# A change to a kernel

A Trainium2 kernel in raw Bass. Each change is traced through the code before it is run; then its result is given, and at the end why.

## The inputs

From the reference program:

~~~python
D_MODEL = 1024
BATCH = 1
SEQ = 512
DEPTH = 1
DEC_BATCH = 8
DEC_SEQ = 1
PAST_LEN = 1024
PAGE_SIZE = 128
MIX_WIDTH = D_MODEL
MLA_WIDTH = D_MODEL // 2
POOL_WIDTH = MIX_WIDTH - MLA_WIDTH
MLA_HEADS = 4
V_HEAD = MLA_WIDTH // MLA_HEADS
QK_NOPE = 128
QK_ROPE = 64
Q_LORA = 384
KV_LORA = 256
MLA_SCALE = (QK_NOPE + QK_ROPE) ** -0.5
Q_BLOCK = 128
POOL_WINDOWS = (2, 4, 8, 16)
POOL_GROUPS = len(POOL_WINDOWS)
POOL_GROUP_W = POOL_WIDTH // POOL_GROUPS
POOL_STATE = max(POOL_WINDOWS) - 1
N_MEM = 256
MEM_HEADS = 4
MEM_HEAD_DIM = D_MODEL // MEM_HEADS
MEM_SCALE = MEM_HEAD_DIM ** -0.5
D_FF = -(-8 * D_MODEL // (3 * 256)) * 256
IN_WIDTH = Q_LORA + KV_LORA + QK_ROPE + POOL_WIDTH
ROPE_THETA = 10000.0
EPS = 1e-6
kernel_name = "hymba_mla_pool_memxattn_step"
~~~

The reference program's inputs, by name, type and shape:

~~~text
x_prompt: float32 [1, 512, 1024]
x_sample: float32 [8, 1, 1024]
mem_prompt: float32 [1, 256, 1024]
cache_kv_latent: float32 [1, 80, 128, 256]
cache_k_rope: float32 [1, 80, 128, 64]
cache_pool: float32 [1, 8, 15, 512]
cache_mem_k: float32 [1, 8, 256, 4, 256]
cache_mem_v: float32 [1, 8, 256, 4, 256]
page_table: int32 [8, 8]
norm_mix: float32 [1, 1024]
w_in: float32 [1, 1024, 1216]
q_norm: float32 [1, 384]
w_uq: float32 [1, 384, 768]
kv_norm: float32 [1, 256]
w_uk: float32 [1, 256, 4, 128]
w_uv: float32 [1, 256, 4, 128]
w_pool: float32 [1, 4, 128, 128]
pool_scale: float32 [1, 512]
w_out: float32 [1, 1024, 1024]
norm_x: float32 [1, 1024]
mem_norm: float32 [1, 1024]
w_xq: float32 [1, 1024, 1024]
w_mk: float32 [1, 1024, 1024]
w_mv: float32 [1, 1024, 1024]
w_xo: float32 [1, 1024, 1024]
norm_ffn: float32 [1, 1024]
w_gate: float32 [1, 1024, 2816]
w_up: float32 [1, 1024, 2816]
w_down: float32 [1, 2816, 1024]
norm_final: float32 [1024]
~~~

## The kernel

This version passes the check below. Parts that the changes do not touch are left out, as marked.

~~~python
from contextlib import ExitStack
import numpy as np
import concourse.bass as bass
from concourse import mybir
F32 = mybir.dt.float32
F32R = mybir.dt.float32r
I32 = mybir.dt.int32
U32 = mybir.dt.uint32
ALU = mybir.AluOpType
ACT = mybir.ActivationFunctionType
AX = mybir.AxisListType.X
P = 128
D = 1024
KD = D // P
TP = 512
NB = 8
T = TP + NB
TH = T // 2
HALF = [(0, TH), (TH, T)]
PROMPT = [(0, TH), (TH, TP)]
# ... lines 21 to 43 left out
RING = 7
IN_TILES = [("ckv", 0), ("ckv", 1), ("krx",), ("up", 3), ("up", 2), ("up", 1), ("up", 0), ("cq", 0), ("cq", 1), ("cq", 2)]
S_IN = 0
S_UK = S_IN + 10
S_POOL = S_UK + 1
S_UQ = S_POOL + 1
S_UV = S_UQ + 3
S_OUT0 = S_UV + 1
# ... lines 52 to 57 stand in the diff
MEM_TILES = ([("mm", j) for j in range(4)] + [("mv", 0, i) for i in (0, 1)] + [("mm", 4), ("mm", 5)] +
             [("mv", 1, i) for i in (0, 1)] + [("mm", 6), ("mm", 7)] + [("mv", h, i) for h in (2, 3) for i in (0, 1)])
S_MEM = S_XQ + KD
S_XO = S_MEM + len(MEM_TILES)
S_FFN = S_XO + KD
# ... lines 63 to 75 left out
        self.at = {k: n for n, k in enumerate(keys)}
# ... lines 77 to 81 left out
def bank_order():
# ... lines 83 to 131 left out
    for m in range(KD):
        o += [("xq", m, f) for f in (0, 1)]
# ... lines 134 to 156 left out
def val_order():
# ... lines 158 to 176 left out
    for b in range(1, NB):
        if b in ADDED:
            o += [("xo1", ADDED[b], 0)]
        o += [("turned", b)]
    o += [("bias",), ("own_p",), ("spread_p",), ("xo1", 4, 0), ("rows",), ("xo1", 5, 0)]
    for n, m in enumerate(OUT_ORDER):
        o += [("xo1", m, f) for f in (0, 1) if f or m >= NFIRST]
# ... lines 184 to 199 left out
def split_order():
# ... lines 201 to 211 left out
    o += [("pv", NH - 1), ("ot",), ("uvs",)]
    for n, m in enumerate(OUT_ORDER):
        o += [("xo1", m, f) for f in (0, 1)]
        if n == MT_AT:
# ... lines 216 to 222 stand in the diff
    o += [("xo2", m, f) for m in range(KD) for f in (0, 1)]
    o += [("h", j, f) for j in range(NF) for f in (0, 1)]
# ... lines 225 to 231 stand in the diff
BY_REST = ("kn", "un", "v")
BY_LOW = ("ot", "py", "pt", "uvs", "mt", "xq", "mv", "cpt", "cpv", "cot")
BY_VALUE = {
    "ssq": lambda norm, *f: ("ms", norm) + f,
    "gain": lambda: ("gT",), "gain2": lambda: ("gT2",), "xs": lambda: ("xs1",), "bc": lambda: ("bc",), "bk": lambda: ("c", 1, 0), "cp": lambda: ("cpT",),
    "in": in_value, "qls": lambda: ("qls",),
    "o": lambda m, f: ("xo1", m, f), "xo": lambda m, f: ("xo2", m, f),
# ... lines 239 to 241 left out
def build(nc, a, consts, outs):
    (y_p, y_s, o_kvp, o_krp, o_poolp, o_mk, o_mv, o_kvs, o_krs, o_pools) = outs
    BANK, VAL, SPLIT = Order(bank_order()), Order(val_order()), Order(split_order())
    REST = Order(rest_order())
    ctx = ExitStack()
    with ctx:
        base = -(-nc.sbuf_base // 64) * 64
        RB = T * 4
        where = {"at": base}
        def take(n):
            at = where["at"]
            where["at"] = at + -(-n // 32) * 32
            assert where["at"] <= nc.sbuf_usable_end, where["at"]
            return at
        def at(name, shape, dt, offset):
            return nc.alloc_sbuf_tensor_at(name, [P] + shape, dt, offset=offset)
        def keep(name, shape, dt=F32):
            return at(name, shape, dt, take(4 * int(np.prod(shape))))
        xT = keep("xT", [KD, T])
        wraw = keep("wraw", [RAW, 1024])
# ... lines 262 to 268 stand in the diff
        row_in_page = small[:, 4 * 16:4 * 16 + 1]
        is_sample = small[:, 4 * 16 + 1:]
        ones = keep("ones", [P])
        fold = keep("fold", [SQ])
        gT = keep("gT", [64])
        o_rstd = where["at"]
# ... lines 275 to 277 left out
        sq = keep("sq", [TH])
        o_tmp = where["at"]
        tmp = keep("tmp", [4, TH])
# ... lines 281 to 307 left out
        g0 = where["at"]
        g1 = nc.sbuf_usable_end
        where["at"] = g0
# ... lines 311 to 316 left out
        o_keys = where["at"]
        kk = keep("kk", [TP], F32R)
        kl = keep("kl", [2, TP], F32R)
        o_wuk = where["at"]
# ... lines 321 to 363 left out
        o_pool = where["at"]
# ... lines 365 to 386 left out
        g_end = where["at"]
        where["at"] = g0
        q_hi = keep("q_hi", [KD, TP], F32R)
        q_lo = keep("q_lo", [KD, TP], F32R)
# ... lines 391 to 408 left out
        sqx = at("sqx", [TH], F32, o_tmp + 2048)
# ... lines 410 to 417 left out
        accx = at("accx", [T], F32, where["at"])
        Pv_pad = keep("Pv_pad", [NB * (VW + 1) + SQ])
        co_nat = keep("co_nat", [MD])
        qcs = keep("qcs", [KD, NB])
        q_by = [at(f"q_by{i}", [2, MD], F32, o) for i, o in enumerate((o_rstd + 2048, o_rstd + 4096, o_tmp, take(2048)))]
        q_rows = nc.dram_tensor("q_rows", [NH, NB, MD], F32, kind="Internal").ap()
        where["at"] = a0
        h_hi = keep("h_hi", [NF, T], F32R)
        h_lo = keep("h_lo", [NF, T], F32R)
        gate = keep("gate", [2, TH])
        sig = keep("sig", [2, TH])
        upv = keep("upv", [2, TH])
        hv = keep("hv", [2, TH])
# ... lines 431 to 436 left out
        ps = ctx.enter_context(nc.psum_tensor("ps", [P, 8, 512], F32))
        accO = ps[:, RING]
        accS = ps[:, RING, KVL:KVL + TPP * SQ]
        def sem(name):
            return ctx.enter_context(nc.semaphore(name))
        bank_full = [sem(f"bank_full{i}") for i in range(RING)]
        bank_free = [sem(f"bank_free{i}") for i in range(RING)]
# ... lines 444 to 448 left out
        rest_hi, rest_left, rest_lo = sem("rest_hi"), sem("rest_left"), sem("rest_lo")
# ... lines 450 to 463 left out
        fold_set = sem("fold_set")
        part_set = sem("part_set")
        folded = sem("folded")
        q_zero = sem("q_zero")
# ... lines 468 to 473 stand in the diff
        pv_done = sem("pv_done")
        inv_made = sem("inv_made")
        inv_placed = sem("inv_placed")
        pad_set = sem("pad_set")
# ... lines 478 to 483 left out
        s_summed = sem("s_summed")
        v_used = sem("v_used")
        vpad_set = sem("vpad_set")
        co_set = sem("co_set")
        mem_sq = sem("mem_sq")
        s_exp, c_exp = sem("s_exp"), sem("c_exp")
        sig_set = sem("sig_set")
        qcs_set = sem("qcs_set")
        q_out = [sem(f"q_out{h}") for h in range(NH)]
        q_in = [sem(f"q_in{i}") for i in range(QBUF)]
        q_spent = sem("q_spent")
        stored = sem("stored")
        kv_st = [sem(f"kv_st{i}") for i in (0, 1)]
        y_st = sem("y_st")
        g_row_in = sem("g_row_in")
# ... lines 499 to 508 left out
        def full(eng, key):
            n = BANK[key]
            eng.wait_ge(bank_full[n % RING], n // RING + 1)
            return ps[:, n % RING]
        own_frees = [0] * RING
        free_count = {}
        for n, key in enumerate(bank_order()):
            if key[0] not in BY_LOW + BY_REST and key[0] not in BY_VALUE and key[0] not in ("sc", "xt"):
                own_frees[n % RING] += 1
                free_count[key] = own_frees[n % RING]
        def copied(eng, c):
            if c % 2:
                eng.wait_ge(hi, SPLIT["x1", c] + 1)
            else:
                eng.wait_ge(val, VAL["x1", c] + 1)
# ... lines 524 to 529 stand in the diff
                eng.wait_ge(rest_lo, REST[key] + 1)
            elif key[0] in BY_VALUE:
                eng.wait_ge(val, VAL[BY_VALUE[key[0]](*key[1:])] + 1)
            elif key[0] == "sc":
                eng.wait_ge(part_set, key[1] + 1)
            else:
                eng.wait_ge(bank_free[BANK[key] % RING], free_count[key])
        def frees(ins, key):
            assert key in free_count
            ins.then_inc(bank_free[BANK[key] % RING], 1)
        w_in, w_uq, w_uv = a["w_in"][0], a["w_uq"][0], a["w_uv"][0]
        def columns(w, c0, k0=0, k1=KD, n=P):
# ... lines 542 to 546 left out
        for c0 in in_cols:
# ... lines 548 to 566 left out
        for key in MEM_TILES:
# ... lines 568 to 584 left out
        def used(eng, s):
            if s >= S_DOWN:
                m, part = divmod(s - S_DOWN, 3)
                if part == 2:
                    full(eng, ("d", m, 1))
                else:
                    eng.wait_ge(down_used, 2 * m + part + 1)
            elif s >= S_FFN:
                j, i = divmod(s - S_FFN, 2)
                full(eng, ("gu"[i], j, 1))
            elif s >= S_XO:
                full(eng, ("xo", s - S_XO, 1))
            elif s >= S_MEM:
                key = MEM_TILES[s - S_MEM]
                if key[0] == "mv" and key[2] == 0:
                    eng.wait_ge(mv_half, key[1] + 1)
                else:
                    full(eng, key[0:2])
            elif s >= S_XQ:
                full(eng, ("xq", s - S_XQ, 1))
            elif s >= S_OUT:
                full(eng, ("o", OUT_ORDER[s - S_OUT], 1))
            elif S_OUT0 <= s < S_UVS:
                full(eng, ("o", s - S_OUT0, 0))
            elif s >= S_UK:
                full(eng, {S_UQ: ("ur", 1, 1), S_UQ + 1: ("un", 1, 1), S_UQ + 2: ("un", 3, 1), S_UK: ("kn", NH - 1),
                           S_POOL: ("py", 0, 1), S_UV: ("v", 3), S_UVS: ("uvs",)}[s])
            else:
                full(eng, ("in", s - S_IN, 1))
# ... lines 614 to 616 left out
        def w(s, k, c0=0, n=P):
# ... lines 618 to 623 left out
        def spent(eng, g, i):
            eng.wait_ge(q_spent, 2 * g + i + 1)
        def cached(eng, n):
            eng.wait_ge((k_in + v_in)[n], 16)
# ... lines 628 to 630 left out
        def store_y(eng, t):
            n = rows_of(t)
            dst = y_p[0, t * P:(t + 1) * P, :] if t < 4 else y_s.rearrange("b t d -> (b t) d")
            eng.dma_start(dst, x_rows[0:n, t, :]).then_inc(y_st, 16)
        block = ctx.enter_context(nc.Block())
        @block.sync
        def _(sp):
# ... lines 638 to 644 left out
            sp.dma_start(ident[:, :], consts[:, 0:P]).then_inc(ident_in, 16)
# ... lines 646 to 673 left out
            for s in range(S_OUT + 3, S_XQ + 2):
# ... lines 675 to 678 left out
                elif s < S_OUT + 8:
                    load_kv(s - S_OUT - 5)
            full(sp, ("o", KD - 1, 1))
            for b in range(3, 7):
                load_kv(b)
                load_w(S_XQ + b - 1)
            for s in range(S_XQ + 6, S_MEM + 2):
                load_w(s)
            for i in range(2, len(MEM_TILES) + 2):
                load_w(S_MEM + i)
                if i == 3:
                    full(sp, ("xq", KD - 1, 1))
# ... lines 691 to 694 left out
                elif i in (9, 10, 11):
                    spent(sp, 8, 1)
                    load_kv(NB + i - 8)
                elif i in (12, 13):
                    full(sp, ("cs", 1, 1))
                    load_kv(NB + i - 8)
                elif i in (14, 15):
# ... lines 702 to 716 left out
        def _(gp):
# ... lines 718 to 806 left out
            for n, (h, i) in enumerate(units()):
# ... lines 808 to 813 left out
                elif i == 2:
                    gp.wait_ge(rest_left, REST["v", 3] + 1)
                else:
                    full(gp, ("rotq", 1, 1))
                gp.tensor_scalar(inv_diag[i][:, :], ident[:, :], stat[:, 3, i:i + 1], 0.0, ALU.mult, ALU.add).then_inc(inv_placed, 1)
# ... lines 819 to 825 left out
            gp.wait_ge(val, VAL["xo1", OUT_ORDER[-1], 1] + 1)
# ... lines 827 to 843 left out
        def _(act):
            splits = [0]
            def split_w(s):
# ... lines 847 to 851 left out
                for c0, c1 in pieces(s):
                    act.activation(whi[:, s % SPL, c0:c1], wraw[:, s % RAW, c0:c1], ACT.Copy).then_inc(w_hi, 1)
            def high(key, dst, src, scale=1.0):
                assert SPLIT[key] == splits[0], key
                splits[0] += 1
                act.activation(dst, src, ACT.Copy, scale=scale).then_inc(hi, 1)
# ... lines 858 to 908 left out
            def turned_weights():
# ... lines 910 to 912 left out
                act.activation(copies[:, :, :, :], ident[:, :].rearrange("p (k x) -> p k x", x=SQ).unsqueeze(2)
                               .to_broadcast([P, P // SQ, P // SQ, SQ]), ACT.Copy).then_inc(copies_made, 1)
                act.activation(ident_r[:, :], ident[:, :], ACT.Copy).then_inc(mask_made, 1)
                act.activation(mask_r[:, :], mask[:, :], ACT.Copy, scale=1e-8).then_inc(mask_made, 1)
                act.activation(minus_r[:, :], ident[:, :], ACT.Copy, scale=-1.0).then_inc(mask_made, 1)
            def gained(m):
                for f, (c0, c1) in enumerate(HALF):
                    after(("cq", m, f))
                    high(("cq", m, f), cqg_hi[:, m, c0:c1], cq[:, m, c0:c1], gain(G_Q + m))
            def pooled(g):
                act.wait_ge(pm_made, 4 - g)
                high(("pm", g), pm_hi[g], pm[(3 - g) % 2][:, :], 1.0 / WINDOWS[g])
            rests = [0]
            def rest_high(key, dst, src):
                assert REST[key] == rests[0]
                rests[0] += 1
                act.activation(dst, src, ACT.Copy).then_inc(rest_hi, 1)
            def rest_low(key, dst, src):
                act.wait_ge(rest_left, REST[key] + 1)
                act.activation(dst, src, ACT.Copy).then_inc(rest_lo, 1)
            def keys_high(h):
                rest_high(("kn", h), kn_hi[:, h, :], full(act, ("kn", h)))
            def keys_low(h):
                rest_low(("kn", h), kn_lo[:, h, :], full(act, ("kn", h)))
            def query_high(h, f):
                c0, c1 = PROMPT[f]
                b = full(act, ("un", h, f))
                if f:
                    act.activation(qs[:, h, :], b[:, TH - NB:TH], ACT.Copy).then_inc(qs_raw, 1)
                rest_high(("un", h, f), A_hi[:, h, c0:c1], b[:, 0:c1 - c0])
            def query_low(h, f):
                c0, c1 = PROMPT[f]
                rest_low(("un", h, f), A_lo[:, h, c0:c1], full(act, ("un", h, f))[:, 0:c1 - c0])
            def value_high(t):
                rest_high(("v", t), v_hi[:, t, :], full(act, ("v", t)))
            def value_low(t):
                rest_low(("v", t), v_lo[:, t, :], full(act, ("v", t)))
            def pool_out(g, f):
                c0, c1 = HALF[f]
                high(("py", g, f), A_hi[:, 4 + g, c0:c1], full(act, ("py", g, f))[:, 0:TH], gain(G_PS + g))
            def rotary_raw(p):
                for f, (c0, c1) in enumerate(HALF):
                    stage(("ur", p, f), qx[:, p, c0:c1], full(act, ("ur", p, f))[:, 0:TH])
            def rotary_high(g):
                for f, (c0, c1) in enumerate(PROMPT):
                    after(("qr", g, f))
                    act.activation(qr[0:RP, 2 * g, c0:c1], qx[0:RP, g, c0:c1], ACT.Copy)
                    high(("qr", g, f), qr[RP:P, 2 * g + 1, c0:c1], qx[RP:P, g, c0:c1])
            for m in range(10):
# ... lines 962 to 964 left out
                if m == 4:
                    for f, (c0, c1) in enumerate(PROMPT):
                        after(("kr", f))
                        high(("kr", f), kk[:, c0:c1], kr[:, c0:c1])
                    roots("nkv", n1)
                if m == 6:
                    for r in (0, 1):
                        after(("c", r, 0))
                        high(("c", r), cT_hi[:, r, :], cT[:, r, 0:TP])
# ... lines 974 to 1022 left out
            query_low(0, 0)
            query_high(1, 0)
            query_low(0, 1)
            rotary_high(0)
            query_high(1, 1)
            query_low(1, 0)
            split_w(S_OUT0)
            query_high(2, 0)
            query_low(1, 1)
            query_high(2, 1)
            query_low(2, 0)
            rotary_high(1)
            query_high(3, 0)
            query_low(2, 1)
            query_high(3, 1)
            query_low(3, 0)
            split_w(S_OUT0 + 1)
            value_high(0)
            query_low(3, 1)
# ... lines 1042 to 1046 left out
            def exps(n):
# ... lines 1048 to 1050 left out
                frees(act.activation(prob[i][:, :], b[:, 0:(i + 1) * P], ACT.Exp, bias=stat[:, 1, i:i + 1],
                                     scale=q_scale[:, i:i + 1], accum_out=stat[:, 2, i:i + 1]), ("s", h, i))
            def attended(h):
                act.wait_ge(pv_done, h + 1)
                high(("pv", h), A_hi[:, h, 0:TP], accO)
# ... lines 1056 to 1060 left out
            for i in range(P // SQ):
                group = slice(SQ * i, SQ * (i + 1))
                ins = act.activation(q_diag_by[group, :, i, :], x[group, 0:NK * NB * NH].rearrange("p (x h) -> p x h", h=NH), ACT.Copy)
# ... lines 1064 to 1067 left out
            for n, (h, i) in enumerate(us):
# ... lines 1069 to 1071 left out
                for k0, k1, r in most:
                    act.activation(PT_hi[h % 2][:, r, :], turned[:, k0:k1, :], ACT.Copy)
                high(("pt", h, i), PT_hi[h % 2][:, rows, :], turned[:, j0:j1, :])
# ... lines 1075 to 1082 left out
            for b in range(NB):
# ... lines 1084 to 1086 left out
                act.activation(S_part[b % 2][:, :], x[:, 0:TPP * SQ], ACT.Copy).then_inc(part_set, 1)
# ... lines 1088 to 1094 left out
            act.activation(S[:, :, :].rearrange("p j t -> p (j t)"), accS, ACT.Exp, bias=srow[:, 5:6], scale=MLA_SCALE,
                           accum_out=srow[:, 6:7]).then_inc(s_exp, 1)
            act.activation(srow[0:SQ, 8:9], srow[0:SQ, 7:8], ACT.Exp, bias=srow[0:SQ, 5:6], scale=MLA_SCALE).then_inc(s_exp, 1)
            high(("ot",), ols_hi[:, :, :, :], full(act, ("ot",))[:, 0:2 * SQ].rearrange("p (r b h) -> p r h b", r=2, b=NB))
            split_w(S_OUT)
            high(("uvs",), A_hi[:, 0:NH, TP:T], full(act, ("uvs",))[:, 0:NH * NB].rearrange("p (h b) -> p h b", h=NH))
            split_w(S_OUT + 1)
            for n, m in enumerate(OUT_ORDER):
# ... lines 1103 to 1107 left out
                for f, (c0, c1) in enumerate(HALF):
                    after(("xo1", m, f))
                    high(("xo1", m, f), B_hi[:, m, c0:c1], xT[:, m, c0:c1], gain(G_X + m))
                if n == MT_AT - 2:
                    roots("mem", mem_ss[:, 2:4])
                if n == MT_AT:
                    for k in range(4):
# ... lines 1115 to 1126 stand in the diff
                    roots("nx", rx[:, 0:4])
            stores = [0]
            def store(dst, h):
                i = stores[0] % 2
                stores[0] += 1
# ... lines 1132 to 1138 left out
            def key_tile(j):
# ... lines 1140 to 1148 left out
                high(("mm", j), mk_hi[:, j // 2 % 2, j % 2, :], kv_T[:, j % 4, :])
# ... lines 1150 to 1154 left out
            def value_tile(h):
# ... lines 1156 to 1160 left out
                act.activation(dst, b, ACT.Copy).then_inc(v_staged, 1)
# ... lines 1162 to 1165 left out
                high(("mv", h), mv_hi[:, h % 2, :, :], b)
                act.wait_ge(v_staged, h + 1)
                store(o_mv, h)
            def cexps(h):
# ... lines 1170 to 1172 left out
                for ip in (0, 1):
                    b = full(act, ("cs", h, ip))
                    for i in (0, 1):
                        c = 2 * ip + i
                        ins = act.activation(Pc[:, h % 2, ip, i, :], b[:, i * NMEM:(i + 1) * NMEM], ACT.Exp,
                                             bias=cstat[:, 1, h % 2, c:c + 1], scale=x_scale[:, 0, c:c + 1],
                                             accum_out=cstat[:, 2, h % 2, c:c + 1])
                    frees(ins, ("cs", h, ip))
            def turned(h):
                for mb in (0, 1):
# ... lines 1183 to 1187 left out
                    high(("cpt", h, mb), PTc_hi[:, mb, :], b)
            def mixed(h):
                if h < 2:
                    spent(act, 8, 1)
                else:
# ... lines 1193 to 1198 stand in the diff
                key_tile(j)
            split_next(("mv", 0, 0))
            cexps(0)
            key_rows(0)
# ... lines 1203 to 1205 left out
            act.activation(Pcs[:, :, :, :], Dc[:, :, :, :], ACT.Exp, scale=MEM_SCALE).then_inc(c_exp, 1)
# ... lines 1207 to 1226 left out
            act.activation(co_nat[:, :], accO[:, 0:MD], ACT.Copy).then_inc(co_set, 1)
            high(("cot",), by_chunk(A_hi), by_row(full(act, ("cot",))))
# ... lines 1229 to 1231 left out
            for m in range(KD):
                split_w(S_XO + m + 2)
                for f, (c0, c1) in enumerate(HALF):
                    after(("xo2", m, f))
                    high(("xo2", m, f), B_hi[:, m, c0:c1], xT[:, m, c0:c1], gain(G_FFN + m))
            for j in range(NF):
# ... lines 1238 to 1244 left out
                for f, (c0, c1) in enumerate(HALF):
                    after(("h", j, f))
                    high(("h", j, f), h_hi[:, j, c0:c1], hv[:, f, :])
# ... lines 1248 to 1267 left out
            for t in (1, 3):
                act.activation(x_rows[:, t, :], x_rows[:, t, :], ACT.Copy, scale=y_rstd[:, t:t + 1]).then_inc(y_act, 1)
# ... lines 1270 to 1273 left out
        def _(dve):
# ... lines 1275 to 1289 left out
            def rest(dst, src, high, g=None):
                if g is None:
                    return dve.tensor_tensor(dst, src, high.bitcast(F32), ALU.subtract)
                return dve.scalar_tensor_tensor(dst, src, g, high.bitcast(F32), ALU.mult, ALU.subtract)
            def low(key, dst, src, high, g=None):
# ... lines 1295 to 1297 left out
                rest(dst, src, high, g).then_inc(lo, 1)
# ... lines 1299 to 1304 left out
            def inverse_rms(norm, width, dst):
                for f, (c0, c1) in enumerate(HALF):
                    b = full(dve, ("ssq", norm, f))
                    value(("ms", norm, f), dve.tensor_scalar(dst[:, c0:c1], b[:, 0:TH], 1.0 / width, EPS, ALU.mult, ALU.add))
                dve.wait_ge(root, ROOTS.index(norm) + 1)
                step(dve.reciprocal(dst[:, :], dst[:, :]))
            def add_residual(key, out_key, m, f):
# ... lines 1312 to 1314 left out
                ins = dve.tensor_tensor(xT[:, m, c0:c1], b[:, 0:TH], xT[:, m, c0:c1], ALU.add)
                value(out_key, ins)
            def scaled(key, dst, r, f, out_key):
# ... lines 1318 to 1320 left out
                ins = dve.tensor_tensor(dst, b[:, 0:TH], r[:, c0:c1], ALU.mult)
# ... lines 1322 to 1325 left out
            dve.tensor_reduce(fold[:, :], ident[:, :].rearrange("p (g x) -> p x g", x=SQ), AX, ALU.add).then_inc(fold_set, 1)
# ... lines 1327 to 1359 left out
            for t in range(4):
                dve.tensor_scalar(n1_diag[:, t, :], ident[:, :], n1[:, t:t + 1], None, ALU.mult)
            value(("n1d",), dve.tensor_scalar(n1_diag_s[0:NB, :], ident[0:NB, 0:NB], n1[0:NB, 4:5], None, ALU.mult))
            def rope(x, dst, rot_key, f, out_key):
# ... lines 1364 to 1367 left out
                frees(dve.tensor_tensor(tmp[:, 1, :], b[:, 0:TH], rope_s[:, c0:c1], ALU.mult), rot_key)
                freed(dve, rot_key)
                value(out_key, dve.tensor_tensor(dst[:, c0:c1], tmp[:, 0, :], tmp[:, 1, :], ALU.add))
            def evicted(m):
                key = IN_TILES[m]
                for f, (c0, c1) in enumerate(HALF):
                    if key[0] == "cq":
                        dst = cq[:, key[1], c0:c1]
                    elif key[0] == "ckv":
                        dst = cT[:, key[1], c0:c1]
                    elif key[0] == "krx":
# ... lines 1379 to 1454 left out
            for g in (0, 1):
# ... lines 1456 to 1463 left out
                for f, (c0, c1) in enumerate(PROMPT):
# ... lines 1465 to 1505 left out
            def turn_first(part):
# ... lines 1507 to 1509 left out
                elif part == 1:
# ... lines 1511 to 1553 left out
            for b in range(1, NB):
                if b in ADDED:
                    add_residual(("o", ADDED[b], 0), ("xo1", ADDED[b], 0), ADDED[b], 0)
# ... lines 1557 to 1570 left out
            value(("own_p",), dve.tensor_scalar(diag[0:SQ, :], ident[0:SQ, 0:SQ], srow[0:SQ, 8:9], None, ALU.mult))
# ... lines 1572 to 1582 left out
            add_residual(("o", 4, 0), ("xo1", 4, 0), 4, 0)
# ... lines 1584 to 1589 left out
            add_residual(("o", 5, 0), ("xo1", 5, 0), 5, 0)
# ... lines 1591 to 1595 left out
            def residual_low(m, f):
                c0, c1 = HALF[f]
                low(("xo1", m, f), B_lo[:, m, c0:c1], xT[:, m, c0:c1], B_hi[:, m, c0:c1], gain(G_X + m))
            split_w(S_OUT + 1)
            for n, m in enumerate(OUT_ORDER):
                split_w(S_OUT + n + 2)
                for f in (0, 1):
                    if f or m >= NFIRST:
                        add_residual(("o", m, f), ("xo1", m, f), m, f)
# ... lines 1605 to 1641 left out
            for m in range(KD):
                split_w(S_XQ + m + 2)
                if m == 0:
                    b = full(dve, ("ssq", "nxs"))
                    step(dve.memset(rx[:, 4:5], 1.0))
# ... lines 1647 to 1653 stand in the diff
                        dve.tensor_copy(qcs[:, m, :], b[:, TH - NB:TH]).then_inc(qcs_set, 1)
                    low(("xq", m, f), q_lo[:, m, c0:c1], b[:, 0:c1 - c0], q_hi[:, m, c0:c1])
                if m == 6:
                    b = full(dve, ("ssq", "nx"))
                    value(("ms", "nx"), dve.tensor_scalar(rx[:, 0:4], b[:, 0:4], 1.0 / D, EPS, ALU.mult, ALU.add))
# ... lines 1659 to 1707 left out
            value(("cdiag",), dve.tensor_scalar(diag[0:NB * NH, :], ident[0:NB * NH, 0:NB * NH], top, None, ALU.mult))
# ... lines 1709 to 1755 left out
            for j in range(NF):
# ... lines 1757 to 1762 left out
                for f, (c0, c1) in enumerate(HALF):
                    b = full(dve, ("u", j, f))
                    settle()
                    ins = dve.tensor_tensor(upv[:, f, :], b[:, 0:TH], rstd[:, c0:c1], ALU.mult)
# ... lines 1767 to 1808 left out
        def _(pe):
            uses, order = [0], bank_order()
            def out(key):
                n = BANK[key]
                assert n == uses[0], key
                uses[0] += 1
                if n >= RING:
                    freed(pe, order[n - RING])
                return ps[:, n % RING]
            def filled(ins, key):
                ins.then_inc(bank_full[BANK[key] % RING], 1)
# ... lines 1820 to 1829 left out
            def tile(key, s, rights, c0=0, n=TH, last_low=None):
                b = out(key)
                for k, right in enumerate(rights):
                    if last_low and k == len(rights) - 1:
                        split(last_low)
                    ins = mm3(b[:, 0:n], w(s, k, c0), right, k == 0, k == len(rights) - 1)
                filled(ins, key)
                return ins
            def sum_squares(norm, order):
                for f, (c0, c1) in enumerate(HALF):
                    pe.wait_ge(sums, 2 * order + f + 1)
                    key = ("ssq", norm, f)
                    filled(pe.matmul(out(key)[:, 0:TH], ones[:, :], acc[:, c0:c1], start=True, stop=True), key)
# ... lines 1843 to 1845 left out
            def turn_x(t, c):
                return pe.transpose(xt[c][:, t * P:(t + 1) * P], x_nat[:, t, c * P:(c + 1) * P], ident[:, :])
# ... lines 1848 to 1954 left out
            held = {}
            def minus_high(key, high):
                pe.wait_ge(rest_hi, REST[key] + 1)
                pe.matmul(held[key], minus_r[:, :], high, start=False, stop=True, skip_group_check=True).then_inc(rest_left, 1)
# ... lines 1959 to 1996 left out
            def rotated(g):
                for f, (c0, c1) in enumerate(HALF):
                    freed(pe, ("ur", g, f))
                    filled(pe.matmul(out(("rotq", g, f))[:, 0:TH], perm[:, :], qx[:, g, c0:c1], start=True, stop=True),
                           ("rotq", g, f))
            before = []
            for h in range(NH):
# ... lines 2004 to 2007 left out
                for f, (c0, c1) in enumerate(PROMPT):
                    key = ("un", h, f)
                    b = out(key)
                    held[key] = b[:, 0:c1 - c0]
                    for k, right in enumerate(latent[f]):
                        ins = mm3(b[:, 0:TH], w(S_UQ + 1 + h // 2, k, h % 2 * P), right, k == 0, k == KQ - 1)
# ... lines 2014 to 2018 left out
            for t in range(4):
                b = out(("v", t))
                held["v", t] = b
# ... lines 2022 to 2052 left out
            def scores(h, i):
                if i == 0:
                    pe.wait_ge(rest_lo, REST["un", h, 1] + 1)
# ... lines 2056 to 2084 left out
            pe.wait_ge(rest_lo, REST["v", 3] + 1)
            def first_out(chunks):
                for k in chunks:
                    ins = mm3(b_first[:, 0:TH], w(S_OUT0, k), (A_hi[:, k, 0:TH], A_lo[:, k, 0:TH]), k == 4, k == NH - 1)
                return ins
            for n, (h, i) in enumerate(us):
# ... lines 2091 to 2103 left out
                elif n > len(us) - 3:
# ... lines 2105 to 2109 left out
            for r in (0, 1):
                ins = pe.transpose(b[0:SQ, r * P:(r + 1) * P], own_c[:, r].rearrange("p b h -> p (b h)"), ident[:, :])
            filled(ins, ("own",))
            def past_scores(b):
                bank = out(("sc", b))
                after(("turned", b))
                for k in range(NK):
# ... lines 2117 to 2119 left out
                    ins = pe.matmul(bank[strip, 0:TPP * SQ].rearrange("p (j t) -> p j t", j=TPP), q_diag[:, c:c + SQ], x,
                                    start=(k < 4), stop=(k + 4 >= NK), skip_group_check=True)
                filled(ins, ("sc", b))
            def fold_scores(b):
                pe.wait_ge(part_set, b + 1)
                c = SQ - NH - NH * b
                pe.matmul(accS, place[:, c:c + P], S_part[b % 2][:, :], start=(b == 0), stop=(b == NB - 1),
                          skip_group_check=True).then_inc(folded, 1)
# ... lines 2128 to 2133 left out
            def out_first(m):
                weights(S_OUT0 + m)
                tile(("o", m, 0), S_OUT0 + m, A(0, TH))
# ... lines 2137 to 2146 left out
            pe.matmul(accO[0:SQ, 0:KVL], diag[0:SQ, :], own_nat[0:SQ, :], start=True, stop=False, skip_group_check=True)
            after(("spread_p",))
            for b in range(NB):
                for j in range(TPP):
                    c = b * TPP * SQ + j * SQ
                    strip = slice(j % 4 * SQ, (j % 4 + 1) * SQ)
                    ins = pe.matmul(accO[strip, 0:KVL], P_pad[:, c:c + SQ], past_c[b][:, j, :],
                                    start=(b == 0 and 0 < j < 4), stop=(b == NB - 1 and j >= 4), skip_group_check=True)
# ... lines 2155 to 2157 left out
            def last_first(k0, k1):
                for k in range(k0, k1):
                    ins = mm3(b5[:, 0:TH], w(S_OUT0 + 5, k), (A_hi[:, k, 0:TH], A_lo[:, k, 0:TH]), k == 0, k == KD - 1)
# ... lines 2161 to 2175 left out
            B = lambda c0, c1: [(B_hi[:, k, c0:c1], B_lo[:, k, c0:c1]) for k in range(KD)]
            for n, m in enumerate(OUT_ORDER):
# ... lines 2178 to 2183 left out
                if n == MT_AT:
                    after(("memn",))
                    for k in range(4):
                        b = out(("mt", k))
                        for c in (0, 1):
                            for t in (0, 1):
# ... lines 2190 to 2195 stand in the diff
                for i in (0, 1):
                    ins = pe.transpose(b[0:NB, i * P:(i + 1) * P], qcs[:, 2 * h + i, :], ident[:, :])
                filled(ins, ("qt", h))
            for m in range(KD):
                weights(S_XQ + m)
# ... lines 2201 to 2207 stand in the diff
                    filled(pe.matmul(b[0:NB, 0:1], s_acc[:, :], ones[:, 0:1], start=True, stop=True), ("ssq", "nxs"))
                if m in (2, 4, 6):
                    query_rows(m // 2 - 1)
                if m == 6:
# ... lines 2212 to 2220 left out
            def key_rows(h):
                b = out(("mn", h))
                for i in (0, 1):
                    freed(pe, ("mm", 2 * h + i))
                    for t in (0, 1):
                        ins = pe.transpose(b[:, (2 * t + i) * P:(2 * t + i + 1) * P],
                                           kv_T[:, (2 * h + i) % 4, t * P:(t + 1) * P], ident[:, :])
                filled(ins, ("mn", h))
            def value_tile(h):
                b = out(("mv", h))
                for i in (0, 1):
                    s = S_MEM + MEM_TILES.index(("mv", h, i))
                    weights(s)
                    for t in (0, 1):
                        rows = slice(t * P, (t + 1) * P)
                        for k in range(4):
# ... lines 2237 to 2239 left out
                            pe.matmul(dst, left[0], right[0], start=first, stop=False, skip_group_check=True)
                            pe.matmul(dst, left[0], right[1], start=False, stop=False, skip_group_check=True)
                            ins = pe.matmul(dst, left[1], right[0], start=False, stop=last, skip_group_check=True)
                    if i == 0:
                        ins.then_inc(mv_half, 1)
# ... lines 2245 to 2250 stand in the diff
                        q = slice((2 * ip + i) * P, (2 * ip + i + 1) * P)
                        for dc in (0, 1):
                            c = 2 * h + dc
                            ins = mm3(b[:, i * NMEM:(i + 1) * NMEM], (q_hi[:, c, q], q_lo[:, c, q]),
                                      (mk_hi[:, h % 2, dc, :], mk_lo[:, h % 2, dc, :]), dc == 0, dc == 1)
                    filled(ins, ("cs", h, ip))
            def turned(h):
                after(("cpn", h))
                for mb in (0, 1):
                    b = out(("cpt", h, mb))
                    for i in range(4):
                        ins = pe.transpose(b[:, i * P:(i + 1) * P], Pc[:, h % 2, i // 2, i % 2, mb * P:(mb + 1) * P], ident[:, :])
# ... lines 2263 to 2273 left out
            def cached_values(b):
# ... lines 2275 to 2277 left out
                for m2 in (0, 1):
                    for h in range(NH):
                        c = b * VW + (m2 * NH + h) * NB
                        ins = pe.matmul(accO[h * SQ:(h + 1) * SQ, 0:MD], Pv_pad[:, c:c + SQ], values_b[:, m2, h * MD:(h + 1) * MD],
                                        start=(b == 0 and m2 == 0), stop=(b == NB - 1 and m2 == 1), skip_group_check=True)
# ... lines 2283 to 2288 stand in the diff
            mem_scores(0)
            key_rows(0)
            value_tile(0)
            b = out(("cmxt",))
            after(("cmx",))
            filled(pe.transpose(b[0:NB * NH, 0:P], cols[:, 3].rearrange("p b h -> p (b h)"), ident[:, :]), ("cmxt",))
# ... lines 2295 to 2331 left out
            def first_cross(k0, k1):
                for k in range(k0, k1):
                    ins = mm3(b0_[:, 0:TH], w(S_XO, k), (A_hi[:, k, 0:TH], A_lo[:, k, 0:TH]), k == 0, k == KD - 1)
# ... lines 2335 to 2338 left out
            for d in (0, 1):
                ins = pe.transpose(b[:, d * P:(d + 1) * P], co_nat[:, d * P:(d + 1) * P], ident[:, :])
# ... lines 2341 to 2349 left out
            for j in range(NF):
                for i, key in enumerate(("g", "u")):
                    s = S_FFN + 2 * j + i
                    weights(s)
                    for f, (c0, c1) in enumerate(HALF):
# ... lines 2355 to 2357 left out
                        ins = tile((key, j, f), s, B(c0, c1), last_low=("xo2", KD - 1, f) if first else None)
                    if first:
                        sum_squares("nf", 3)
            def turn_rows(key, t, chunks):
                n, c = rows_of(t), t * P
                b = out(key)
                for i, m in enumerate(chunks):
                    ins = pe.transpose(b[0:n, i * P:(i + 1) * P], xT[:, m, c:c + n], ident[:, :])
                filled(ins, key)
            for m in range(KD):
                b = [out(("d", m, f)) for f in (0, 1)]
                for part, (k0, k1) in enumerate(DPART):
                    s = S_DOWN + 3 * m + part
                    weights(s)
                    for f, (c0, c1) in enumerate(HALF):
                        if m == 0 and part == 2:
                            split(("h", NF - 1, f))
                        elif m == 0:
                            split(("h", k1 - 1, f))
                        for k in range(k0, k1):
                            ins = mm3(b[f][:, 0:TH], w(s, k - k0), (h_hi[:, k, c0:c1], h_lo[:, k, c0:c1]), k == 0, k == NF - 1)
# ... lines 2379 to 2392 left out
            for t in range(4):
                ins = pe.transpose(b[:, t * P:(t + 1) * P], xT[:, KD - 1, t * P:(t + 1) * P], ident[:, :])
            filled(ins, ("z", 0))
            b = out(("z", 1))
            filled(pe.transpose(b[0:NB, 0:P], xT[:, KD - 1, TP:T], ident[:, :]), ("z", 1))
            assert uses[0] == len(BANK.at)
# ... lines 2399 to 2404 left out
def constants():
# ... lines 2406 to 2410 left out
    mask = np.where(k <= q, f(0), f(BIG))
# ... lines 2412 to 2440 left out
~~~

## The check

Each version is built for the chip and then run in the instruction-level simulator with its race detector on. The run must end, and the outputs must be finite and agree with the reference within bounds. A version can fail by a data race, a semaphore race, a deadlock, NaN or inf, wrong values, a read of memory that it has not written, or a refusal by the build. The simulator fills memory that was never written with NaN and refuses most reads of bytes that still belong to an earlier tile.

## Change 1, to the kernel above

~~~diff
--- before.py
+++ after.py
@@ -52,6 +52,7 @@
 NFIRST = 6
 OUT_ORDER = [6, 0, 1, 2, 3, 4, 5, 7]
 MT_AT = 6
+M_REST = 3
 S_UVS = S_OUT0 + NFIRST
 S_OUT = S_UVS + 1
 S_XQ = S_OUT + KD
@@ -216,7 +217,7 @@
             o += [("mt", k) for k in range(4)]
     def pair(key, h):
         return [(key, h, 0), (key, h, 1)]
-    o += [("xq", m, f) for m in range(KD) for f in (0, 1)]
+    o += [("xq", m, f) for m in range(M_REST) for f in (0, 1)]
     o += [("mm", j) for j in range(4)] + [("mv", 0), ("mm", 4), ("mm", 5)] + pair("cpt", 0) + [("mv", 1)] + pair("cpv", 0)
     o += [("mm", 6), ("mm", 7)] + pair("cpt", 1) + [("mv", 2)] + pair("cpv", 1) + pair("cpt", 2) + [("mv", 3)]
     o += pair("cpv", 2) + pair("cpt", 3) + [("cot",)] + pair("cpv", 3)
@@ -225,7 +226,7 @@
     return o
 def rest_order():
     return ([("kn", h) for h in range(NH)] + [("un", h, f) for h in range(NH) for f in (0, 1)] +
-            [("v", t) for t in range(4)])
+            [("v", t) for t in range(4)] + [("xq", m, f) for m in range(M_REST, KD) for f in (0, 1)])
 ROOTS = ["n1", "nkv", "nq", "mem", "nxs", "nx", "nf", "nz"]
 def in_value(m, f):
     return IN_TILES[m] + (f,)
@@ -262,7 +263,9 @@
         whi = keep("whi", [SPL, 1024], F32R)
         wlo = keep("wlo", [SPL, 1024], F32R)
         ident = keep("ident", [P])
+        o_perm = where["at"]
         perm = keep("perm", [P])
+        minus_x = at("minus_x", [P], F32R, o_perm)
         mask = keep("mask", [P])
         small = keep("small", [4 * 16 + 1 + NB])
         rcnt = small[:, 0:4 * 16].rearrange("p (g n) -> p g n", g=4)
@@ -468,6 +471,7 @@
         q_built = sem("q_built")
         wuk_turned = sem("wuk_turned")
         mask_made = sem("mask_made")
+        minus_made = sem("minus_made")
         qrs_set = sem("qrs_set")
         qs_raw = sem("qs_raw")
         copies_made = sem("copies_made")
@@ -524,6 +528,8 @@
         def freed(eng, key):
             if key[0] == "xt":
                 copied(eng, key[1])
+            elif key[0] == "xq" and key[1] >= M_REST:
+                eng.wait_ge(rest_lo, REST[key] + 1)
             elif key[0] in BY_LOW:
                 eng.wait_ge(lo, SPLIT[key] + 1)
             elif key[0] in BY_REST:
@@ -1115,12 +1121,24 @@
                         b = full(act, ("mt", k))
                         act.activation(mT_hi[:, 2 * k, :], b[:, 0:NMEM], ACT.Copy, scale=gain(G_MEM + 2 * k))
                         high(("mt", k), mT_hi[:, 2 * k + 1, :], b[:, NMEM:2 * NMEM], gain(G_MEM + 2 * k + 1))
+            def query_low(m, f):
+                c0, c1 = PROMPT[f]
+                rest_low(("xq", m, f), q_lo[:, m, c0:c1], full(act, ("xq", m, f))[:, 0:c1 - c0])
+            act.activation(minus_x[:, :], ident[:, :], ACT.Copy, scale=-1.0).then_inc(minus_made, 1)
             for m in range(KD):
                 split_w(S_XQ + m + 2)
                 if m == 0:
                     roots("nxs", rx[:, 4:5])
                 for f, (c0, c1) in enumerate(PROMPT):
-                    high(("xq", m, f), q_hi[:, m, c0:c1], full(act, ("xq", m, f))[:, 0:c1 - c0])
+                    b = full(act, ("xq", m, f))
+                    if m < M_REST:
+                        high(("xq", m, f), q_hi[:, m, c0:c1], b[:, 0:c1 - c0])
+                        continue
+                    if f:
+                        act.activation(qcs[:, m, :], b[:, TH - NB:TH], ACT.Copy).then_inc(qcs_set, 1)
+                    rest_high(("xq", m, f), q_hi[:, m, c0:c1], b[:, 0:c1 - c0])
+                    if m > M_REST or f:
+                        query_low(*((m, 0) if f else (m - 1, 1)))
                 if m in (2, 4, 6):
                     query_rows(m // 2 - 1)
                 if m == 6:
@@ -1193,6 +1211,7 @@
                     act.wait_ge(v_used, 4)
                 for dc in (0, 1):
                     high(("cpv", h, dc), A_hi[:, 2 * h + dc, 0:TP], full(act, ("cpv", h, dc)))
+            query_low(KD - 1, 1)
             key_tile(0)
             query_rows(3)
             for j in (1, 2, 3):
@@ -1647,7 +1666,7 @@
                     value(("ms", "nxs"), dve.tensor_scalar(rx[0:NB, 4:5], b[0:NB, 0:1], 1.0 / D, EPS, ALU.mult, ALU.add))
                     dve.wait_ge(root, ROOTS.index("nxs") + 1)
                     value(("rx",), dve.reciprocal(rx[:, 4:5], rx[:, 4:5]))
-                for f, (c0, c1) in enumerate(PROMPT):
+                for f, (c0, c1) in enumerate(PROMPT if m < M_REST else []):
                     b = full(dve, ("xq", m, f))
                     dve.wait_ge(hi, SPLIT["xq", m, f] + 1)
                     if f:
@@ -2190,6 +2209,11 @@
                                 ins = pe.transpose(b[:, (2 * c + t) * P:(2 * c + t + 1) * P],
                                                    m_nat[:, t, (2 * k + c) * P:(2 * k + c + 1) * P], ident[:, :])
                         filled(ins, ("mt", k))
+            def minus_queries(m, f):
+                c0, c1 = PROMPT[f]
+                pe.wait_ge(rest_hi, REST["xq", m, f] + 1)
+                pe.matmul(held["xq", m, f], minus_x[:, :], q_hi[:, m, c0:c1], start=False, stop=True,
+                          skip_group_check=True).then_inc(rest_left, 1)
             def query_rows(h):
                 b = out(("qt", h))
                 pe.wait_ge(qcs_set, 2 * h + 2)
@@ -2201,7 +2225,13 @@
                 for f, (c0, c1) in enumerate(HALF):
                     if m == 0:
                         split(("xo1", OUT_ORDER[KD - 2], f))
-                    ins = tile(("xq", m, f), S_XQ + m, B(c0, c1), last_low=("xo1", KD - 1, f) if m == 0 else None)
+                    tile(("xq", m, f), S_XQ + m, B(c0, c1), last_low=("xo1", KD - 1, f) if m == 0 else None)
+                    if m >= M_REST:
+                        held["xq", m, f] = ps[:, BANK["xq", m, f] % RING, 0:PROMPT[f][1] - PROMPT[f][0]]
+                    if (m, f) == (M_REST, 0):
+                        pe.wait_ge(minus_made, 1)
+                    elif m >= M_REST:
+                        minus_queries(*((m, 0) if f else (m - 1, 1)))
                 if m == 0:
                     b = out(("ssq", "nxs"))
                     pe.wait_ge(s_summed, 1)
@@ -2245,6 +2275,8 @@
                 filled(ins, ("mv", h))
             def mem_scores(h):
                 split(("mm", 2 * h + 1))
+                if 2 * h + 1 >= M_REST:
+                    pe.wait_ge(rest_lo, REST["xq", 2 * h + 1, 1] + 1)
                 for ip in (0, 1):
                     b = out(("cs", h, ip))
                     for i in (0, 1):
@@ -2283,6 +2315,7 @@
                 ins.then_inc(v_used, 1)
             split(("mt", 3))
             key_tile(0)
+            minus_queries(KD - 1, 1)
             query_rows(3)
             for j in (1, 2, 3):
                 key_tile(j)
~~~

### Trace

1. The diff, hunk by hunk.
   - `M_REST = 3` is added.
   - `split_order`: `xq` keys remain only for m = 0..2.
   - `rest_order`: ten keys `("xq", 3..7, f)` are appended after `("v", 3)`.
   - SBUF: `minus_x`, [P] F32R, is laid over `perm` at `o_perm`.
   - A new semaphore, `minus_made`.
   - `freed`: for `xq` with m >= 3 it waits on `rest_lo`.
   - ACT: new `query_low`, the write of `minus_x`, and for m >= 3 `qcs` with `qcs_set`, `rest_high` and `query_low`. `query_low(7, 1)` stands before `key_tile(0)`.
   - DVE: its `xq` loop runs only for m < 3.
   - PE: `minus_queries`, `held["xq", m, f]`, a wait in `mem_scores`, and `minus_queries(7, 1)` after `key_tile(0)`.

2. REST indices. `kn` has 4 keys, `un` 8 and `v` 4, so `("xq",3,0)` is 16 and `("xq",7,1)` is 25. ACT calls `rest_high` in the order (3,0), (3,1), ..., (7,1), and `assert REST[key] == rests[0]` holds from 16 on. The lows come at m=3 f=1: (3,0); m=4 f=0: (3,1); m=4 f=1: (4,0); m=7 f=1: (7,0); and at the end (7,1). PE's minus calls have the same order. The printed counters agree.

3. Does `minus_x` destroy a `perm` still needed? The printed reader is `rotated(g)` on PE, `perm[:, :]` for `rotq`. ACT writes `minus_x` after `full(act, ("mt", k))`, and PE issues `mt` long after `rotq`. The Trainium skill's TensorE page says MATMULs complete in program order, so the read has ended. 128 × 4 bytes fit exactly. PE waits `minus_made >= 1` at (3,0), after that tile and before any minus matmul. The printed uses close.

4. Can the minus matmuls deadlock? PE at m=4: tile(4,0), then `minus_queries(3,1)`, which waits for `rest_hi` of (3,1); ACT gave that in m=3. Then tile(4,1) and `minus_queries(4,0)`, which waits for ACT's high of (4,0). ACT at m=4 f=0 does that high first and then waits in `query_low(3,1)` for `rest_left`, which PE gives without needing (4,1)'s high. At the end PE issues tile(7,1), minus(7,0), `key_tile(0)`, minus(7,1); ACT does high (7,1), low (7,0), and low (7,1) before its own `key_tile(0)`. No cycle shows in these lines.

5. Bank reuse. From `xq 0 0` as position 0, PE's outputs are: xq0 at 0,1; ssq nxs 2; xq1 3,4; xq2 5,6; qt0 7; xq3 8,9; xq4 10,11; qt1 12; xq5 13,14; xq6 15,16; qt2 17; ssq nx 18; xq7 19,20; mm0 21. With `RING = 7`, `mm0` replaces position 14, which is xq5 f=1, low already required by `freed`. xq7 f=1 at 20 is replaced at 27, after its minus matmul in PE order. The held bank is safe. The minus matmul uses `start=False`, adding only the 260 or 252 prompt columns, so the sample columns stay intact.

6. Does `mem_scores` see all of `q_lo`? h=0 reads chunks 0 and 1, both made by DVE before its later `mm` lows. h=1 reads chunks 2 and 3: the `mm` split count covers 2, and `rest_lo` of ("xq",3,1) covers 3. h=3 waits for ("xq",7,1). An ACT low follows the minus, which follows the high, so `q_hi` is covered too. This closes.

7. `qcs_set` now has two incrementing engines. DVE: `dve.tensor_copy(qcs[:, m, :], ...).then_inc(qcs_set, 1)` for m = 0, 1, 2. ACT: `act.activation(qcs[:, m, :], ...).then_inc(qcs_set, 1)` for m = 3..7. PE waits `pe.wait_ge(qcs_set, 2 * h + 2)`. Formerly DVE alone counted, in m order. Now each wait needs a check of which increments may meet it.

8. h=0, value 2: PE has not yet issued tile xq3, so ACT cannot have incremented. Only DVE's m=0 and m=1 can satisfy it. This wait is sound.

9. h=1, value 4, placed after both tiles of m=4. The wanted increments are DVE 0, 1, 2 and ACT 3, since the transposes read chunks 2 and 3. ACT's increment for m=4 needs only `full(act, ("xq", 4, 1))`, which PE fills before this wait. Could the count be DVE 0, 1 plus ACT 3, 4, with DVE's m=2 missing? Something must order DVE's m=2 copy before ACT's m=4 copy, or before the PE wait.
   - Banks: tile (4,1) at 11 frees 4, which is xq1 f=1, requiring DVE's low (1,1) only. `out(("qt", 1))` at 12 frees 5, xq2 f=0, requiring low (2,0). DVE's m=2 copy belongs to f=1, after that low. The first reuse that needs xq2 f=1 is xq5 f=0 at 13, later than the wait.
   - Weights: PE's `weights(S_XQ + 4)` needs DVE's part for that tile, which DVE makes in `split_w(S_XQ + m + 2)` at the head of m=2, before the copy.
   - ACT's own path: for the `xq` keys, `rest_hi`, `rest_left` and `rest_lo` run between ACT and PE alone. Its `hi` increments inform DVE but do not wait for it. `query_rows(0)` on ACT depends on qt0, which needs DVE's m=1 only.
   - ACT's `split_w(S_XQ + 6)` at m=4 could lean on the raw ring or the split ring. It would order the copy only through DVE's split of S_XQ+5, one slot back, made at m=3. The body of `split_w` and the values of RAW and SPL are left out, but PE loads ahead by two tiles, so a ring of one slot does not fit the scheme.

10. So when DVE is late at xq2 f=1, the count reaches 4 without the write of `qcs[:, 2, :]`, and PE would transpose chunk 2 while DVE may still write it. The m=2 increment of DVE and the m=3 and m=4 increments of ACT have no order between them. This is a wait that different sets of increments can meet; the unordered read of chunk 2 is its consequence.

11. h=2, value 6: PE has by then reused xq2 f=1's bank through `freed`, whose `lo` wait follows DVE's copy in time as well as order. DVE's three are present and ACT's are in order, so 6 implies ACT's 3, 4, 5. h=3, value 8 is the whole total. Only h=1 is open.

12. Operands: ACT reads PSUM and writes F32R or F32 in SBUF; `minus_x` and `q_hi` are both F32R. `ins` is no longer assigned from `tile` in the `xq` loop, and no printed line there reads it. No refusal is seen.

13. Ranking: the riskiest spot is `qcs_set >= 4` at `query_rows(1)`. The mixed counting is structural, so a race detector should object to the semaphore at that wait on any schedule; a data race on `qcs[:, 2, :]` follows from the same gap but needs a late DVE to give wrong data. Values would probably be right on an ordinary schedule. The forecast is a semaphore race.

Verdict before the run: it fails with a semaphore race (chance of passing: 9 in 100).

### Result

The version failed with a semaphore race.

~~~text
SemaphoreRace: Activation (I-1631) increments semaphore 201:qcs_set from 4 to 5 and is not ordered after PE (I-7130)'s wait for it >= 4, which can be met by DVE (I-3404) (incremented it to 3) and also by this update: on hardware the wait may pass after either.
~~~

## Trying a fix

Steps 9 and 10: PE (I-7130) waits for `qcs_set` >= 4; Activation's I-1631, 4 to 5, can replace DVE's I-3404. The repair counts DVE alone: every `query_rows` from h=1 on follows a `minus_queries` whose `rest_hi` wait covers Activation's copies, so no new semaphore is needed.

~~~diff
--- before.py
+++ after.py
@@ -1136,5 +1136,5 @@
                         continue
                     if f:
-                        act.activation(qcs[:, m, :], b[:, TH - NB:TH], ACT.Copy).then_inc(qcs_set, 1)
+                        act.activation(qcs[:, m, :], b[:, TH - NB:TH], ACT.Copy)
                     rest_high(("xq", m, f), q_hi[:, m, c0:c1], b[:, 0:c1 - c0])
                     if m > M_REST or f:
@@ -2217,5 +2217,5 @@
             def query_rows(h):
                 b = out(("qt", h))
-                pe.wait_ge(qcs_set, 2 * h + 2)
+                pe.wait_ge(qcs_set, min(2 * h + 2, M_REST))
                 for i in (0, 1):
                     ins = pe.transpose(b[0:NB, i * P:(i + 1) * P], qcs[:, 2 * h + i, :], ident[:, :])
~~~

DVE's count ends at 3, so h=1 requires chunk 2. Before h=1, 2 and 3, PE has waited for `rest_hi` of (4,0), (6,0) and (7,1), each issued on ACT after the copies needed. `rotary_high` already relies on a later ACT increment covering an earlier write. A left-out wait on `qcs_set` or a fault after this point, such as reused memory now written by ACT, remains possible; passing is likelier. Chance of passing: 77 in 100.

The patched version passed the check.

The pass confirms the cure in the simulator; the patched version was not run on a chip. Only DVE now increments `qcs_set`, so no Activation increment can stand in. It adds no wait and keeps the move to Activation, but the cover of Activation's copies of `qcs` now rests on `minus_queries` standing before `query_rows` in PE's order.

## Why change 1 failed

The rule that decides: for a wait for at least a count, an increment that it did not count and that can stand in for one that it counted must be ordered after the wait or after the increments that it counted. In the starting kernel DVE alone incremented `qcs_set` in the printed lines, in m order.

A chip could be harmed: with DVE late, PE may transpose `qcs[:, 2, :]` before it is written; the harm was not run.

The trace in hindsight. The forecast of a semaphore race was right. Step 9 decided it, with qt1 at position 12 freeing only xq2 f=0, and the bank of xq2 f=1 first reused at 13.

Step 9 also leaned on left-out lines: the body of `split_w` and the values of RAW and SPL, closed by "a ring of one slot does not fit the scheme". The message settles that doubt, since it finds no order. The words "PE loads ahead by two tiles" in that step are false: SP loads with `load_w`, Activation and DVE split two tiles ahead with `split_w(S_XQ + m + 2)`, and PE calls `weights(S_XQ + m)` for the tile at hand. The second danger of steps 10 and 13, the read of chunk 2, has the same cause, and the patched version lacks it because PE waits for DVE's third increment.

To carry over. When part of a loop's producing work moves to another engine but keeps the old counting semaphore, check for each wait whether an increment of either engine that the wait does not count can stand in for one that it counts. If it is ordered neither after the wait nor after the counted increments, add such an order, or let the semaphore count one engine and cover the other engine's work by a semaphore of its own or by a wait that already follows that work.
